# A change to a kernel

A Trainium2 kernel in raw Bass. Each change is traced through the code before it is run; then its result is given, and at the end why.

## The inputs

From the reference program:

~~~python
D_MODEL = 1024
BATCH = 1
SEQ = 512
DEPTH = 2
NORM_EPS = 1e-6
ROPE_BASE = 10000.0
RW_HEADS = 4
RW_HEAD_DIM = 64
RW_DIM = RW_HEADS * RW_HEAD_DIM
RW_DECAY_RANK = 32
RW_A_RANK = 32
RW_V_RANK = 32
RW_GATE_RANK = 64
RW_GN_EPS = 64e-5
RW_IN = 3 * RW_DIM + RW_DECAY_RANK + RW_A_RANK + RW_GATE_RANK
RET_HEADS = 4
RET_HEAD_DIM = 64
RET_DIM = RET_HEADS * RET_HEAD_DIM
RET_CHUNK = 128
RET_IN = 4 * RET_DIM
MLA_HEADS = 8
MLA_NOPE = 64
MLA_ROPE = 32
MLA_V = 64
MLA_Q_RANK = 384
MLA_KV_RANK = 256
MLA_DIM = MLA_HEADS * MLA_V
MLA_IN = MLA_Q_RANK + MLA_KV_RANK + MLA_ROPE
ATTN_BLOCK = 128
IN_DIM = RW_IN + RET_IN + MLA_IN
MIX_DIM = RW_DIM + RET_DIM + MLA_DIM
D_FF = -(-(8 * D_MODEL) // (3 * 256)) * 256
N_EVEN = (DEPTH + 1) // 2
N_ODD = DEPTH // 2
RG_WIDTH = D_MODEL
RG_HEADS = 8
RG_HEAD_DIM = RG_WIDTH // RG_HEADS
RG_CONV = 4
RG_C = 8.0
RG_CONV_LEFT = 2
SC_WIDTH = D_MODEL
SC_CONV = 3
SC_CONV_LEFT = 1
EVEN_IN = 2 * RG_WIDTH + 4 * SC_WIDTH
GLA_HEADS = 4
def setup_inputs(seed=0):
    out = dict(first_inputs(seed))
    for name, value in second_inputs(seed + 1).items():
        if name != "x":
            out[name + "_2"] = value
    return out
def setup_inputs(seed=0):
    import zlib
    import numpy as np
    out = dict(_drawn_inputs(seed))
    spreads = {}
    factors = {'rw_gn_b': 3.125,
     'rw_v0': 28.192,
     'mla_q_norm': 3.71,
     'rg_gate_b_2': 8.0,
     'rw_v1': 6.404,
     'rw_v2': 6.641}
    for name, (base, spread) in spreads.items():
        noise = np.random.default_rng([zlib.crc32(name.encode()), seed]).standard_normal(out[name].shape)
        drawn = base * np.exp(spread * noise) if base else spread * noise
        out[name] = jnp.asarray(drawn.astype(out[name].dtype))
    for name, factor in factors.items():
        out[name] = (out[name] * factor).astype(out[name].dtype)
    return out
~~~

## The kernel

This version passes the check below. Parts that the changes do not touch are left out, as marked.

~~~python
from contextlib import ExitStack
import numpy as np
import concourse.bass as bass
from concourse import mybir
ALU = mybir.AluOpType
ACT = mybir.ActivationFunctionType
F32 = mybir.dt.float32
F32R = mybir.dt.float32r
I32 = mybir.dt.int32
AX_X = mybir.AxisListType.X
P = 128
D = 1024
T = 512
NT = T // P
# ... lines 15 to 18 left out
RW_DIM = RW_H * RW_HD
# ... lines 20 to 22 left out
RW_CHUNK = 64
NC = T // RW_CHUNK
# ... lines 25 to 37 left out
SLOTS = 2
SLOT = 2048
NEG = -3.0e38
LEVELS = (2, 4, 8, 16, 32)
# ... lines 42 to 45 left out
for _l in range(DEPTH):
    for _name, _n in (("attn_norm", DT), ("mu", RW_PA), ("w0", 2), ("a0", 2), ("k_k", 2), ("k_a", 2),
                      ("r_k", 2), ("gn_w", 2), ("gn_b", 2), ("v0", 2), ("q_norm", QT), ("kv_norm", KVT),
                      ("ffn_norm", DT)):
        _par(f"{_name}{_l}", _n)
_par("final_norm", DT)
for _name, _n in (("even_pre", DT), ("even_post", DT), ("conv_w", 4 * DT), ("conv_b", DT), ("gate_b", 4 * DT),
                  ("lam", 2 * DT), ("sc_w", 3 * DT), ("odd_pre", DT), ("odd_post", DT), ("b_gate", 2 * GLA_H),
                  ("gla_norm", 2)):
    _par(_name, _n)
NPAR = sum(c for _, c in PAR.values())
CON = {}
def _con(name, n):
    CON[name] = (sum(c for _, c in CON.values()), n)
_con("ident", P)
_con("ones", P)
# ... lines 62 to 71 stand in the diff
_con("carry", T)
NCON = sum(c for _, c in CON.values())
def constants():
    c = np.zeros((P, NCON), np.float32)
    def put(name, a):
        o, n = CON[name]
        c[:, o:o + n] = a
    i = np.arange(P)
    row, col = i[:, None], i[None, :]
    same = row // RW_CHUNK == col // RW_CHUNK
    put("ident", np.eye(P))
    put("ones", 1.0)
    put("ones64", same)
    rot = np.zeros((P, P))
# ... lines 86 to 90 left out
    put("rot_ret", rot)
    rot = np.zeros((P, MLA_ROPE))
# ... lines 93 to 95 left out
        else:
            rot[MLA_NOPE + m - 16, m] = 1.0
    put("rot_mla", rot)
    put("ident_heads", np.eye(P)[:, :RW_HD] + np.eye(P)[:, RW_HD:])
    put("upper", same & (row <= col))
# ... lines 101 to 110 stand in the diff
        np.float32(10000.0) ** (-(np.float32(2) * (i % 16).astype(np.float32)) / np.float32(32)),
    ], axis=1)
    put("inv_freq", inv)
    gap = np.arange(T)[None, :] - i[:, None]
    for h in range(RET_H):
        o, _ = CON["decay"]
        gamma = 1.0 - 2.0 ** (-5.0 - h)
        c[:, o + h * T:o + (h + 1) * T] = np.where(gap >= 0, gamma ** np.maximum(gap, 0), 0.0) * 64 ** -0.5
    put("carry", (np.arange(T) % GLA_CHUNK != 0)[None, :])
# ... lines 120 to 167 left out
        return np.concatenate([cols(w, s, P) for s in starts], axis=1)
# ... lines 169 to 212 left out
    return np.concatenate([out[name].ravel() for name, _ in slab_plan()])
def pack_gates(x):
    return np.ascontiguousarray(x["rg_gate_w_2"][0].reshape(4, DT, P, P).transpose(2, 1, 0, 3).reshape(P, DT, 4 * P))
def pack_params(x):
    a = np.zeros((P, NPAR), np.float32)
    def put(name, v):
        o, n = PAR[name]
        a[:, o:o + n] = v.reshape(n, P).T
    for l in range(DEPTH):
        for name, src in (("attn_norm", "attn_norm"), ("mu", "rw_mu"), ("w0", "rw_w0"), ("a0", "rw_a0"),
                          ("k_k", "rw_k_k"), ("k_a", "rw_k_a"), ("r_k", "rw_r_k"), ("gn_w", "rw_gn_w"),
                          ("gn_b", "rw_gn_b"), ("q_norm", "mla_q_norm"), ("kv_norm", "mla_kv_norm"),
                          ("ffn_norm", "ffn_norm")):
# ... lines 226 to 258 left out
        self.sem, self.value = None, 0
    def up(self, sem):
        self.given[id(sem)] = self.given.get(id(sem), 0) + 1
        self.sem, self.value = sem, self.given[id(sem)]
        return sem
    def next(self, sem, n=1):
        self.seen[id(sem)] = self.seen.get(id(sem), 0) + n
        return self.seen[id(sem)]
def two_blocks(nc, x_in, pos_in, slabs_in, par_in, small_in, gates_in, con_in, out):
    with ExitStack() as ctx:
        def sb(name, shape, dt=F32):
            return ctx.enter_context(nc.sbuf_tensor(name, shape, dt))
        def sem(name):
            return ctx.enter_context(nc.semaphore(name))
# ... lines 273 to 299 left out
        def A(t, n=1):
            return arena[:, t:t + n, :]
# ... lines 302 to 305 left out
        def cst(name):
            o, n = CON[name]
            return con[:, o:o + n]
# ... lines 309 to 320 left out
        psum_ready, act_released, dve_released = sem("psum_ready"), sem("act_released"), sem("dve_released")
        act_done, dve_done, pool_done = sem("act_done"), sem("dve_done"), sem("pool_done")
# ... lines 323 to 349 left out
        mix_ret_ready = sem("mix_ret_ready")
# ... lines 351 to 357 left out
        lower_off_ready = sem("lower_off_ready")
        inverse_ready = sem("inverse_ready")
        end_diagonal_ready = sem("end_diagonal_ready")
        transition_ready = sem("transition_ready")
        state_ready = sem("state_ready")
        outputs_ready = sem("outputs_ready")
# ... lines 364 to 415 left out
        def finished(key):
            return book[key][0] + 1
        def bank(key):
            return banks[book[key][0] % BANKS]
        def taken(key):
            _, who, count = book[key]
            return released[who], count
        block = ctx.enter_context(nc.Block())
        @block.tensor
        def _(pe):
            cnt = Count()
            def group(key, owner):
                n = len(order)
                if n >= BANKS:
                    _, who, count = book[order[n - BANKS]]
                    pe.wait_ge(released[who], count)
                owned[owner].append(key)
                book[key] = (n, owner, len(owned[owner]))
                order.append(key)
                return banks[n % BANKS]
# ... lines 436 to 483 left out
            def token_major(out, name, j, start, stop):
                high, low = split_slab(name)
                js = slice(j * P, (j + 1) * P)
# ... lines 487 to 513 left out
            def low_rank(l, n, r):
                w = small[:, LORA + l * RW_DIM:LORA + (l + 1) * RW_DIM]
                for hp in range(2):
                    gemm(("z", l, n, hp), "act", rows, [w[r, hp * P:(hp + 1) * P]], [A(16)[r, 0, :]])
# ... lines 518 to 585 left out
            def retention(l):
# ... lines 587 to 608 left out
                for hp in range(2):
                    pe.wait_ge(*taken(("ry", l, hp)))
                    gemm(("rss", l, hp), "act", rows, [cst("ones64")], [A(41 + hp)[:, 0, :]])
            def rwkv(l):
                pe.wait_ge(bonus_product_ready, cnt.next(bonus_product_ready))
                for hp in range(2):
                    gemm(("bonus", l, hp), "dve", rows, [cst("ones64")], [A(37 + hp)[:, 0, :]])
                pe.wait_ge(scan_inputs_ready, cnt.next(scan_inputs_ready))
                pe.wait_ge(values_ready, cnt.next(values_ready))
                for n, src in enumerate((14, 33, 35, 27)):
                    if src == 27:
                        pe.wait_ge(k_carried, cnt.next(k_carried))
                    for hp in range(2):
                        b = group(("tok", l, n, hp), "act")
                        for j in range(NT):
                            mm = pe.transpose(b[:, j * P:(j + 1) * P], A(src + hp)[:, 0, j * P:(j + 1) * P],
# ... lines 625 to 703 stand in the diff
                    for c0 in range(0, NC - 1, 2):
                        j = c0 // 2
                        for hp in range(2):
                            o = j * P + hp * 64
                            for n, (left, right) in enumerate(terms):
                                for e in range(2):
                                    hd = 2 * hp + e
                                    for c in range(c0, min(c0 + 2, NC - 1)):
                                        r = slice(64 * (c % 2), 64 * (c % 2) + 64)
                                        mm = pe.matmul(ways[c % 2][64 * e:64 * e + 64, o:o + 64], tokm(left, j, hd)[r],
# ... lines 714 to 751 stand in the diff
                    bk = group(("st", l, c), "dve")
                    for hp in range(2):
                        o = hp * 64
                        for e in range(2):
                            er = slice(64 * e, 64 * e + 64)
# ... lines 757 to 776 stand in the diff
                    gemm(("yvar", l, hp), "act", rows, [cst("ones64")], [A(51 + hp)[:, 0, :]])
            pe.wait_ge(ones_loaded, 16)
            for l in range(DEPTH):
                pair(f"in{l}_r", [("pa", l, 0), ("pa", l, 1)], ["dve"] * 2, parts_step, lambda: norm_sum(("attn", l)))
                pair(f"in{l}_k", [("pa", l, 2), ("pa", l, 3)], ["dve"] * 2)
# ... lines 782 to 806 left out
                for m in range(DT // 2):
                    w = out_weights(m)
                    bk = group(("o", l, m), "dve")
# ... lines 810 to 827 left out
                            split_gemm(("up", l, 0), "dve", split_tiles(both, DT * P, DT), fn_parts, parts_step)
# ... lines 829 to 857 left out
            for m in range(2):
                w = split_tiles(split_slab(f"even_out{m}"), 0, 2 * DT)
                bk = group(("eo", m), "act")
# ... lines 861 to 913 left out
            def gla_scores(hd):
                pe.wait_ge(gla_inputs_ready, cnt.next(gla_inputs_ready))
                for d in range(2):
                    b = group(("gs", hd, d), "dve")
                    for j in range(NT):
                        js = slice(j * P, (j + 1) * P)
                        mm = pe.matmul(b[:, js], gla_t(hd, d, 2)[:, js], gla_t(hd, d, 1)[:, js], start=(j == 0), stop=(j == NT - 1))
                    mm.then_inc(psum_ready, 1)
                for d in range(2):
                    b = group(("gkt", hd, d), "act")
                    for j in range(NT):
                        js = slice(j * P, (j + 1) * P)
# ... lines 926 to 931 left out
                for steps in GLA_PARTS:
                    ways = [group(("gkv", hd, d, steps), "dve") for d in range(2)]
# ... lines 934 to 942 left out
            def gla_outputs(hd):
# ... lines 944 to 946 left out
                for eh in range(2):
                    b = group(("go", hd, eh), "act")
                    for j in range(NT):
                        js = slice(j * P, (j + 1) * P)
# ... lines 951 to 974 left out
            for m in range(DT // 2):
                w = split_tiles(split_slab(f"odd_out{m // 2}"), (m % 2) * DT * P, DT)
                bk = group(("oo", m), "act")
# ... lines 978 to 992 left out
        def _(act):
            cnt = Count()
            f = act.activation
            def copy_out(key, dst, rows=slice(0, P), n=T, scale=1.0, func=ACT.Copy):
                act.wait_ge(psum_ready, finished(key))
                b = bank(key)
                f(dst, b[rows, 0:n], func, scale=scale).then_inc(cnt.up(act_released), 1)
# ... lines 1000 to 1005 left out
            def prepare(name):
                for n in range(len(splits), min(split_index[name] + 2, len(split_slabs))):
                    slab, cols = plan[slab_index[split_slabs[n]]]
                    at = slab_index[slab]
# ... lines 1010 to 1026 left out
            for l in range(DEPTH):
# ... lines 1028 to 1064 left out
                for n in range(2):
                    act.wait_ge(psum_ready, finished(("rv", l, n)))
                    b = bank(("rv", l, n))
                    for i in range(2):
                        ins = f(A(21 + n)[:, 0, i * 256:(i + 1) * 256], b[:, i * 256:(i + 1) * 256], ACT.Copy,
                                scale=rstd_token[:, 2 * n + i:2 * n + i + 1])
                        ins.then_inc(cnt.up(act_released if i else act_done), 1)
# ... lines 1072 to 1088 left out
                for n, (dst, bias) in enumerate(((25, "w0"), (29, "a0"))):
                    for hp in range(2):
                        act.wait_ge(psum_ready, finished(("z", l, n, hp)))
                        b = bank(("z", l, n, hp))
                        f(A(dst + hp)[:, 0, :], b[:, :], ACT.Sigmoid, bias=pr(f"{bias}{l}", hp)).then_inc(cnt.up(act_released), 1)
                act.wait_ge(praw_used, cnt.next(praw_used, 3))
                for u in range(MLA_H * NT):
# ... lines 1096 to 1101 left out
                    f(A(47 + u % 3)[:, 0, 0:n], b[:, 0:n], ACT.Exp, bias=stat[:, 1, u:u + 1],
                                 scale=MLA_SCALE, accum_out=stat[:, 2, u:u + 1]).then_inc(cnt.up(act_released), 1)
# ... lines 1104 to 1119 left out
                if l:
                    for hp in range(2):
                        act.wait_ge(psum_ready, finished(("vgate", l, hp)))
                        b = bank(("vgate", l, hp))
                        f(A(hp)[:, 0, :], b[:, :], ACT.Sigmoid, bias=pr(f"v0{l}", hp)).then_inc(cnt.up(act_released), 1)
                for hp in range(2):
                    act.wait_ge(psum_ready, finished(("ry", l, hp)))
                    b = bank(("ry", l, hp))
                    f(A(39 + hp)[:, 0, :], b[:, :], ACT.Copy).then_inc(cnt.up(act_done), 1)
                    f(A(41 + hp)[:, 0, :], b[:, :], ACT.Square).then_inc(cnt.up(act_released), 1)
# ... lines 1130 to 1132 left out
                prepare(f"out{l}_0")
                for n in range(4):
                    for hp in range(2):
                        dst = A((41, 43, 45, 47)[n], 2).rearrange("p a (j d) -> p (a j) d", d=RW_DIM)
                        act.wait_ge(psum_ready, finished(("tok", l, n, hp)))
# ... lines 1138 to 1154 stand in the diff
                        dst = A(to, 2).rearrange("p a (j d) -> p (a j) d", d=RW_DIM)
                        f(dst[:, :, hp * P:(hp + 1) * P], b[:, :].rearrange("p (j d) -> p j d", d=P), ACT.Copy).then_inc(cnt.up(act_released), 1)
                for n in range(2):
                    copy_out(("Nc", l, n), A(27 + n)[:, 0, 0:(4 - n) * P], n=(4 - n) * P)
                for k in MIX_ORDER[0:4]:
# ... lines 1160 to 1168 stand in the diff
                for hp in range(2):
                    deviation(("yvar", l, hp), A(51 + hp)[:, 0, :], RW_HD, 1)
                act.wait_ge(mix_rw_ready, cnt.next(mix_rw_ready))
                for k in MIX_ORDER[6:8]:
                    high(MIX_HIGH[k], A(k)[:, 0, :])
# ... lines 1174 to 1211 left out
            def recurrence(m):
                for d in range(2):
                    for g in range(2):
# ... lines 1215 to 1218 left out
                        f(A(26 + 2 * d + g)[:, 0, :], b[:, :], ACT.Sigmoid,
                                     bias=pr("gate_b", (d * 2 + g) * DT + m)).then_inc(cnt.up(act_released), 1)
# ... lines 1221 to 1260 left out
            for m in range(DT):
                act.wait_ge(residual_ready, cnt.next(residual_ready))
                f(R(HN_HIGHS[m]), h[:, m, :], ACT.Copy, scale=pr("odd_pre", m)).then_inc(cnt.up(high_ready), 1)
# ... lines 1264 to 1284 left out
            for n in range(4):
# ... lines 1286 to 1292 left out
                for jj in range(2):
                    act.wait_ge(psum_ready, finished(("gv", n, jj)))
                    b = bank(("gv", n, jj))
                    dst = A(8 + 4 * jj, 4).rearrange("p (i a) d -> p i (a d)", i=2)
# ... lines 1297 to 1344 left out
        def _(dve):
# ... lines 1346 to 1383 left out
            def prepare(name):
                for n in range(len(splits), min(split_index[name] + 2, len(split_slabs))):
                    slab, cols = plan[slab_index[split_slabs[n]]]
                    at = slab_index[slab] % SLOTS
# ... lines 1388 to 1435 left out
            for l in range(DEPTH):
# ... lines 1437 to 1482 left out
                for m in range(RW_PA):
# ... lines 1484 to 1488 left out
                    dst = A(10 + m)[:, 0, :]
# ... lines 1490 to 1579 left out
                for hp in range(2):
                    dve.wait_ge(*taken(("z", l, 0, hp)))
                    dve.tensor_tensor_scan(A(27 + hp)[:, 0, :], cst("carry"), A(25 + hp)[:, 0, :], 0.0, MUL, ADD).then_inc(cnt.up(dve_done), 1)
                dve.wait_ge(cnt.sem, cnt.value)
                tt(A(25, 2), A(27, 2), A(25, 2), SUB).then_inc(cnt.up(decay_summed), 1)
                for u in range(MLA_H * NT + 3):
                    if u < MLA_H * NT:
# ... lines 1587 to 1590 left out
                        tt(diag, diag, cst("causal"), ADD).then_inc(cnt.up(dve_done), 1)
# ... lines 1592 to 1596 left out
                    if 0 <= w < MLA_H * NT:
# ... lines 1598 to 1602 left out
                        cp(A(50 + w % 2)[:, 0, 0:n], b[:, 0:n]).then_inc(cnt.up(dve_released), 1)
                        dve.reciprocal(stat[:, 3, w:w + 1], stat[:, 2, w:w + 1]).then_inc(cnt.up(dve_done), 1)
                    w = u - 3
                    if w >= 0:
# ... lines 1607 to 1611 left out
                        ts(A(43 + i)[:, 0, hd * 64:(hd + 1) * 64], b[:, 0:64], stat[:, 3, w:w + 1], None,
                                      MUL).then_inc(cnt.up(dve_released), 1)
# ... lines 1614 to 1647 left out
                for hp in range(2):
                    off = 0
                    for j in range(NT):
                        n = T - j * P
                        for hd in (2 * hp, 2 * hp + 1):
                            dve.wait_ge(psum_ready, finished(("rs", l, hd, j)))
                            b = bank(("rs", l, hd, j))
                            dst = flat(43 + 5 * hp, 5)[:, (hd % 2) * 1280 + off:(hd % 2) * 1280 + off + n]
                            tt(dst, b[:, 0:n], con[:, o + hd * T:o + hd * T + n], MUL).then_inc(cnt.up(dve_released), 1)
# ... lines 1657 to 1662 left out
                for hp in range(2):
# ... lines 1664 to 1666 left out
                    dve.wait_ge(cnt.sem, cnt.value)
                    tt(A(2 + hp)[:, 0, :], y, A(23 + hp)[:, 0, :], MUL).then_inc(cnt.up(mix_ret_ready if hp else dve_done), 1)
                dve.wait_ge(values_ready, cnt.next(values_ready))
                for hp in range(2):
                    dve.wait_ge(psum_ready, finished(("bonus", l, hp)))
                    b = bank(("bonus", l, hp))
                    tt(A(37 + hp)[:, 0, :], b[:, :], v_(hp), MUL).then_inc(cnt.up(dve_released), 1)
                prepare(f"out{l}_0")
                def bc(name):
# ... lines 1676 to 1705 stand in the diff
                    dve.wait_ge(psum_ready, finished(("G", l, 1)))
                    width = (NC - 1 + 1 - n) // 2 * P
                    tt(A(49 + n)[:, 0, 0:width], bank(("G", l, n))[:, 0:width], A(51 + n)[:, 0, 0:width],
# ... lines 1709 to 1731 stand in the diff
                    tt(new, bank(("st", l, c))[:, 0:P], A(27 + c % 2)[:, 0, c // 2 * P:(c // 2 + 1) * P],
                       ADD).then_inc(cnt.up(dve_released), 1)
                    dve.wait_ge(cnt.sem, cnt.value)
                    cp(stat[:, 0, 0:1], stat[:, 1, 0:1]).then_inc(cnt.up(state_ready), 1)
                    if c in fillers:
                        fillers[c]()
                for k in MIX_ORDER[0:6]:
                    low(k, A(k)[:, 0, :], MIX_HIGH[k])
                for hp in range(2):
# ... lines 1741 to 1743 left out
                    stt(y, b[:, :], -1.0 / RW_HD, y, MUL, ADD).then_inc(cnt.up(dve_released), 1)
# ... lines 1745 to 1760 left out
                for half in range(2):
                    for j in range(half * FH, (half + 1) * FH):
# ... lines 1763 to 1771 left out
                        tt(a, A(j % 2)[:, 0, :], b[:, :], MUL).then_inc(cnt.up(dve_released), 1)
# ... lines 1773 to 1777 left out
                    if half == 0:
                        for m in range(DT):
# ... lines 1780 to 1782 left out
                            tt(h[:, m, :], h[:, m, :], b[:, :], ADD).then_inc(cnt.up(dve_released), 1)
# ... lines 1784 to 1918 left out
            def gla_states(hd):
# ... lines 1920 to 1932 left out
                for parts in (GLA_PARTS[0:2], GLA_PARTS[2:4]):
# ... lines 1934 to 1940 left out
                    for step in sorted({step for steps in parts for step in steps}):
                        dve.wait_ge(cnt.sem, cnt.value)
                        for d in range(2):
                            c = step if d == 0 else NC - 1 - step
                            fresh, last = kv[d, step]
# ... lines 1946 to 1950 left out
                            if last:
                                ins.then_inc(cnt.up(dve_released), 1)
# ... lines 1953 to 2002 left out
        def _(pool):
            cnt = Count()
            pool.wait_ge(con_loaded, 16)
            for l in range(DEPTH):
                pool.wait_ge(krope_ready, cnt.next(krope_ready))
                pool.wait_ge(psum_ready, finished(("rv", l, 1)))
                src = A(30)[64:96]
                pool.tensor_copy(A(31, 8)[64:96], src.broadcast_to((32, 8, T))).then_inc(cnt.up(krope_spread), 1)
# ... lines 2011 to 2013 left out
                if l:
# ... lines 2015 to 2017 left out
                    pool.tensor_tensor(first, first, gate, ALU.mult).then_inc(cnt.up(pool_done), 1)
# ... lines 2019 to 2025 left out
                pool.tensor_tensor(A(12, 2), A(12, 2), A(35, 2), ALU.mult).then_inc(cnt.up(k_decayed), 1)
                pool.wait_ge(r_decayed, cnt.next(r_decayed))
                pool.wait_ge(cnt.sem, cnt.value)
                chunked = lambda t: A(t, 2).rearrange("p a (c t) -> p (a c) t", t=RW_CHUNK)
# ... lines 2030 to 2044 stand in the diff
                    eye = cst("ident_heads")[:, None, None, :].broadcast_to((P, NT, 2, RW_HD))
                    ends = decay_end[:, :, n::2].rearrange("p a j -> p j a")[:, :, :, None].broadcast_to((P, NT, 2, RW_HD))
                    pool.tensor_tensor(diagonal, eye, ends, ALU.mult).then_inc(cnt.up(end_diagonal_ready if n else pool_done), 1)
            total = A(8)[:, 0, :]
# ... lines 2049 to 2056 left out
        @block.sync
        def _(sp):
# ... lines 2059 to 2064 left out
            at = 0
            for n, (name, cols) in enumerate(plan):
# ... lines 2067 to 2072 left out
                src = slabs_in[at:at + P * cols].rearrange("(p n) -> p n", p=P)
                sp.dma_start(ring[:, n % SLOTS, 0:cols], src).then_inc(slab_loaded[n % SLOTS], 16)
# ... lines 2075 to 2109 left out
~~~

## The check

Each version is built for the chip and then run in the instruction-level simulator with its race detector on. The run must end, and the outputs must be finite and agree with the reference within bounds. A version can fail by a data race, a semaphore race, a deadlock, NaN or inf, wrong values, a read of memory that it has not written, or a refusal by the build. The simulator fills memory that was never written with NaN and refuses most reads of bytes that still belong to an earlier tile.

## Change 1, to the kernel above

~~~diff
--- before.py
+++ after.py
@@ -62,10 +62,12 @@
 _con("inv_freq", 2)
 FIRST_CON = 2 * P + 2
 for _name in ("ones64", "rot_ret", "upper", "upper_strict", "lower", "lower_strict",
-              "upper_pair", "lower_pair", "causal"):
+              "causal"):
     _con(_name, P)
+for _name in ("own_upper", "own_upper_strict", "own_upper_pair", "own_lower_pair"):
+    _con(_name, RW_CHUNK)
 for _b in LEVELS:
-    _con(f"lower_off{_b}", P)
+    _con(f"lower_off{_b}", RW_CHUNK)
 _con("ident_heads", RW_HD)
 _con("rot_mla", MLA_ROPE)
 _con("decay", RET_H * T)
@@ -101,10 +103,13 @@
     put("upper_strict", same & (row < col))
     put("lower", same & (row >= col))
     put("lower_strict", same & (row > col))
-    put("upper_pair", (row // 2 == col // 2) & (row < col))
-    put("lower_pair", (row // 2 == col // 2) & (row > col))
+    at, to = (i % RW_CHUNK)[:, None], np.arange(RW_CHUNK)[None, :]
+    put("own_upper", at <= to)
+    put("own_upper_strict", at < to)
+    put("own_upper_pair", (at // 2 == to // 2) & (at < to))
+    put("own_lower_pair", (at // 2 == to // 2) & (at > to))
     for b in LEVELS:
-        put(f"lower_off{b}", (row // (2 * b) == col // (2 * b)) & (row // b > col // b))
+        put(f"lower_off{b}", (at // (2 * b) == to // (2 * b)) & (at // b > to // b))
     put("causal", np.where(col <= row, 0.0, NEG))
     inv = np.stack([
         np.float32(10000.0) ** (-(np.float32(2) * (i % 32).astype(np.float32)) / np.float32(64)),
@@ -625,79 +630,69 @@
                                               cst("ident"))
                         mm.then_inc(psum_ready, 1)
                 Af, Bf, Kf, Rf = 33, 29, 12, 10
-                def gram(name, owner, left, right, hp):
-                    pair_of = [group((name, l, hp, e), owner) for e in range(2)]
-                    for j in range(NT):
-                        for e, b in enumerate(pair_of):
-                            r = slice(64 * e, 64 * e + 64)
-                            mm = pe.matmul(b[:, j * P:(j + 1) * P], A(left + hp)[r, 0, j * P:(j + 1) * P],
-                                           A(right + hp)[r, 0, j * P:(j + 1) * P], start=(j == 0), stop=(j == NT - 1))
-                            if j == NT - 1:
-                                mm.then_inc(psum_ready, 1)
+                def rows_of(s):
+                    return slice(64 * s, 64 * s + 64)
+                def block(hp, j):
+                    return slice(hp * 256 + j * 64, hp * 256 + j * 64 + 64)
+                def gram(name, owner, left, right):
+                    heads = [group((name, l, e), owner) for e in range(2)]
+                    for hp in range(2):
+                        for j in range(NT):
+                            for e in range(2):
+                                for s in range(2):
+                                    c = slice((2 * j + s) * 64, (2 * j + s + 1) * 64)
+                                    mm = pe.matmul(heads[e][rows_of(s), block(hp, j)], A(left + hp)[rows_of(e), 0, c],
+                                                   A(right + hp)[rows_of(e), 0, c], start=(hp == 0 and j == 0),
+                                                   stop=(hp == 1 and j == NT - 1))
+                    mm.then_inc(psum_ready, 2)
+                def blocks(name, owner, left, right):
+                    bk = group(name, owner)
+                    for hp in range(2):
+                        for j in range(NT):
+                            for s in range(2):
+                                at = (rows_of(s), 0, block(hp, j))
+                                mm = pe.matmul(bk[rows_of(s), block(hp, j)], A(left)[at], A(right)[at],
+                                               start=(hp == 0 and j == 0), stop=(hp == 1 and j == NT - 1))
+                    mm.then_inc(psum_ready, 1)
                 def tokm(t, j, hd):
                     return flat(t, 2)[:, j * RW_DIM + hd * 64:j * RW_DIM + (hd + 1) * 64]
-                for hp in range(2):
-                    gram("L", "act", Af, Bf, hp)
-                    gram("N", "dve", Bf, Af, hp)
-                    gram("M", "dve", Kf, Af, hp)
-                    if hp == 0:
-                        low_rank(l, 2, slice(64, 128))
-                    Xt, X, Lo, T1 = A(23, 2), A(21, 2), A(19, 2), A(49, 2)
-                    for n, b in enumerate(LEVELS):
-                        pe.wait_ge(lower_off_ready, cnt.next(lower_off_ready))
-                        for e in range(2):
-                            if n:
-                                pe.wait_ge(*taken(("Xt", l, hp, n - 1, e)))
-                            else:
-                                pe.wait_ge(inverse_ready, cnt.next(inverse_ready))
-                            bk = group(("T1", l, hp, n, e), "act")
-                            for j in range(NT):
-                                js = slice(j * P, (j + 1) * P)
-                                mm = pe.matmul(bk[:, js], Lo[:, e, js], Xt[:, e, js], start=(j == 0), stop=(j == 3))
-                            mm.then_inc(psum_ready, 1)
-                        for e in range(2):
-                            pe.wait_ge(*taken(("T1", l, hp, n, e)))
-                            if n:
-                                pe.wait_ge(*taken(("X", l, hp, n - 1, e)))
-                            bk = group(("Xt", l, hp, n, e), "dve")
-                            for j in range(NT):
-                                js = slice(j * P, (j + 1) * P)
-                                mm = pe.matmul(bk[:, js], X[:, e, js], T1[:, e, js], start=(j == 0), stop=(j == 3))
-                            mm.then_inc(psum_ready, 1)
-                            if n < len(LEVELS) - 1:
-                                bk = group(("X", l, hp, n, e), "dve")
-                                for j in range(NT):
-                                    js = slice(j * P, (j + 1) * P)
-                                    mm = pe.matmul(bk[:, js], T1[:, e, js], X[:, e, js], start=(j == 0), stop=(j == 3))
-                                mm.then_inc(psum_ready, 1)
-                    for e in range(2):
-                        pe.wait_ge(*taken(("Xt", l, hp, len(LEVELS) - 1, e)))
-                    bk = group(("MV", l, hp), "act")
-                    pe.wait_ge(*taken(("tok", l, 0, 1)))
+                def by_token(name, left, right, hp):
+                    bk = group((name, l, hp), "act")
                     for j in range(NT):
                         for e in range(2):
-                            js = slice(j * P, (j + 1) * P)
                             c0 = j * P + e * 64
-                            mm = pe.matmul(bk[:, c0:c0 + 64], A(51 + e)[:, 0, js], tokm(41, j, 2 * hp + e),
-                                           start=(j == 0 and e == 0), stop=(j == 3 and e == 1))
+                            for s in range(2):
+                                mm = pe.matmul(bk[rows_of(s), c0:c0 + 64], A(left + e)[rows_of(s), 0, block(hp, j)],
+                                               right(j, e)[rows_of(s)], start=(j == 0 and e == 0), stop=(j == 3 and e == 1))
                     mm.then_inc(psum_ready, 1)
-                    bk = group(("W", l, hp), "act")
-                    for j in range(NT):
-                        for e in range(2):
-                            js = slice(j * P, (j + 1) * P)
-                            c0 = j * P + e * 64
-                            mm = pe.matmul(bk[:, c0:c0 + 64], Xt[:, e, js], tokm(43, j, 2 * hp + e),
-                                           start=(j == 0 and e == 0), stop=(j == 3 and e == 1))
-                    mm.then_inc(psum_ready, 1)
-                    pe.wait_ge(*taken(("MV", l, hp)))
-                    bk = group(("U", l, hp), "act")
-                    for j in range(NT):
-                        for e in range(2):
-                            js = slice(j * P, (j + 1) * P)
-                            c0 = j * P + e * 64
-                            mm = pe.matmul(bk[:, c0:c0 + 64], Xt[:, e, js], A(35 + hp)[:, 0, c0:c0 + 64],
-                                           start=(j == 0 and e == 0), stop=(j == 3 and e == 1))
-                    mm.then_inc(psum_ready, 1)
+                gram("L", "act", Af, Bf)
+                gram("N", "dve", Bf, Af)
+                gram("M", "dve", Kf, Af)
+                low_rank(l, 2, slice(64, 128))
+                last = len(LEVELS) - 1
+                for n in range(len(LEVELS)):
+                    for e in range(2):
+                        pe.wait_ge(lower_off_ready, cnt.next(lower_off_ready))
+                        if n:
+                            pe.wait_ge(*taken(("Xt", l, n - 1, e)))
+                        else:
+                            pe.wait_ge(inverse_ready, cnt.next(inverse_ready))
+                        blocks(("T1", l, n, e), "act", 19 + e, 23 + e)
+                    for e in range(2):
+                        pe.wait_ge(*taken(("T1", l, n, e)))
+                        if n:
+                            pe.wait_ge(*taken(("X", l, n - 1, e)))
+                        blocks(("Xt", l, n, e), "dve", 21 + e, 49 + e)
+                        if n < last:
+                            blocks(("X", l, n, e), "dve", 49 + e, 21 + e)
+                    if n < 2:
+                        pe.wait_ge(*taken(("tok", l, 0, 1)))
+                        by_token("MV", 51, lambda j, e: tokm(41, j, 2 * n + e), n)
+                for e in range(2):
+                    pe.wait_ge(*taken(("Xt", l, last, e)))
+                for hp in range(2):
+                    by_token("W", 23, lambda j, e: tokm(43, j, 2 * hp + e), hp)
+                    by_token("U", 23, lambda j, e: A(35 + hp)[:, 0, j * P + e * 64:j * P + e * 64 + 64], hp)
                 state = flat(14, 3)
                 def chunk_products(name, owner, terms):
                     ways = [group((name, l, n), owner) for n in range(2)]
@@ -714,38 +709,38 @@
                                                        tokm(right, j, hd)[r], start=(c < 2 and hp == 0 and n == 0),
                                                        stop=(c + 2 >= NC - 1 and hp == 1 and n == len(terms) - 1))
                     mm.then_inc(psum_ready, 2)
-                def own_scores(name, left, hp):
-                    gram(name, "dve", left, Rf, hp)
-                def read_keys(hp):
-                    bk = group(("read", l, hp), "dve")
+                def read_keys():
+                    ways = [group(("read", l, s), "dve") for s in range(2)]
                     for e in range(2):
-                        pe.wait_ge(*taken(("RB", l, hp, e)))
-                    for j in range(NT):
-                        js = slice(j * P, (j + 1) * P)
-                        for e in range(2):
-                            mm = pe.matmul(bk[64 * e:64 * e + 64, js], tokm(25, j, 2 * hp + e), A(17 + 2 * hp + e)[:, 0, js],
-                                           start=(j == 0), stop=(j == NT - 1))
-                    mm.then_inc(psum_ready, 1)
+                        pe.wait_ge(*taken(("RB", l, e)))
+                    for hp in range(2):
+                        for j in range(NT):
+                            for s in range(2):
+                                for e in range(2):
+                                    mm = pe.matmul(ways[s][rows_of(e), block(hp, j)], tokm(25, j, 2 * hp + e)[rows_of(s)],
+                                                   A(17 + e)[rows_of(s), 0, block(hp, j)], start=(hp == 0 and j == 0),
+                                                   stop=(hp == 1 and j == NT - 1))
+                    mm.then_inc(psum_ready, 2)
                 outputs_of = []
                 def own_outputs(hp):
-                    bk = group(("y", l, hp), "act")
-                    outputs_of.append(bk)
-                    for e in range(2):
-                        pe.wait_ge(*taken(("RK", l, hp, e)))
+                    if hp == 0:
+                        outputs_of.extend(group(("y", l, s), "act") for s in range(2))
+                        for e in range(2):
+                            pe.wait_ge(*taken(("RK", l, e)))
                     for j in range(NT):
-                        js = slice(j * P, (j + 1) * P)
-                        for src, scores in ((31, 17), (41, 21)):
-                            for e in range(2):
-                                mm = pe.matmul(bk[64 * e:64 * e + 64, js], tokm(src, j, 2 * hp + e),
-                                               A(scores + 2 * hp + e)[:, 0, js], start=(j == 0 and src == 31), stop=False)
-                    mm.then_inc(psum_ready, 1)
+                        for src, scores in ((31, 17), (41, 19)):
+                            for s in range(2):
+                                for e in range(2):
+                                    mm = pe.matmul(outputs_of[s][rows_of(e), block(hp, j)], tokm(src, j, 2 * hp + e)[rows_of(s)],
+                                                   A(scores + e)[rows_of(s), 0, block(hp, j)],
+                                                   start=(hp == 0 and j == 0 and src == 31), stop=False)
+                    if hp:
+                        mm.then_inc(psum_ready, 2)
                 pe.wait_ge(*taken(("U", l, 1)))
                 chunk_products("G", "dve", ((25, 45),))
                 chunk_products("Nc", "act", ((45, 31), (47, 41)))
-                for hp in range(2):
-                    own_scores("RB", Bf, hp)
-                fillers = {1: lambda: own_scores("RK", Kf, 0), 2: lambda: own_scores("RK", Kf, 1), 3: lambda: read_keys(0),
-                           4: lambda: read_keys(1), 5: lambda: own_outputs(0), 6: lambda: own_outputs(1)}
+                gram("RB", "dve", Bf, Rf)
+                fillers = {1: lambda: gram("RK", "dve", Kf, Rf), 3: read_keys}
                 pe.wait_ge(transition_ready, cnt.next(transition_ready))
                 for c in range(1, NC - 1):
                     pe.wait_ge(state_ready, cnt.next(state_ready))
@@ -757,20 +752,24 @@
                             mm = pe.matmul(bk[er, o:o + 64], A(49 + c % 2)[er, 0, c // 2 * P + o:c // 2 * P + o + 64],
                                            state[er, c * P + o:c * P + o + 64], start=(hp == 0), stop=(hp == 1))
                     mm.then_inc(psum_ready, 1)
-                    fillers[c]()
-                for hp in range(2):
-                    pe.wait_ge(*taken(("read", l, hp)))
+                    if c in fillers:
+                        fillers[c]()
+                for hp in range(2):
+                    own_outputs(hp)
+                for s in range(2):
+                    pe.wait_ge(*taken(("read", l, s)))
                 pe.wait_ge(state_ready, cnt.next(state_ready))
-                for hp, bk in enumerate(outputs_of):
-                    for c in range(1, NC):
-                        cs = slice(c * 64, (c + 1) * 64)
+                for c in range(1, NC):
+                    for hp in range(2):
                         for e in range(2):
-                            er = slice(64 * e, 64 * e + 64)
-                            mm = pe.matmul(bk[er, cs], state[er, c * P + hp * 64:c * P + (hp + 1) * 64],
-                                           A(Rf + hp)[er, 0, cs], start=False, stop=(c == NC - 1))
-                    mm.then_inc(outputs_ready, 1)
-                for hp in range(2):
-                    pe.wait_ge(*taken(("y", l, hp)))
+                            er = rows_of(e)
+                            mm = pe.matmul(outputs_of[c % 2][er, block(hp, c // 2)], state[er, c * P + hp * 64:c * P + (hp + 1) * 64],
+                                           A(Rf + hp)[er, 0, c * 64:(c + 1) * 64], start=False,
+                                           stop=(c >= NC - 2 and hp == 1))
+                mm.then_inc(outputs_ready, 2)
+                for hp in range(2):
+                    for s in range(2):
+                        pe.wait_ge(*taken(("y", l, s)))
                     gemm(("ymean", l, hp), "dve", rows, [cst("ones64")], [A(49 + hp)[:, 0, :]])
                 for hp in range(2):
                     pe.wait_ge(y_squares_ready, cnt.next(y_squares_ready))
@@ -1138,17 +1137,17 @@
                         b = bank(("tok", l, n, hp))
                         f(dst[:, :, hp * P:(hp + 1) * P], b[:, :].rearrange("p (j d) -> p j d", d=P),
                                      ACT.Copy).then_inc(cnt.up(act_released), 1)
-                for hp in range(2):
+                for e in range(2):
+                    copy_out(("L", l, e), A(17 + e)[:, 0, :])
+                act.wait_ge(mix_ret_ready, cnt.next(mix_ret_ready))
+                for i in range(2):
+                    copy_out(("z", l, 2, i), A(39 + i)[:, 0, :])
+                for n in range(len(LEVELS)):
                     for e in range(2):
-                        copy_out(("L", l, hp, e), A(17 + e)[:, 0, :])
-                    if hp == 0:
-                        act.wait_ge(mix_ret_ready, cnt.next(mix_ret_ready))
-                        for i in range(2):
-                            copy_out(("z", l, 2, i), A(39 + i)[:, 0, :])
-                    for n in range(len(LEVELS)):
-                        for e in range(2):
-                            copy_out(("T1", l, hp, n, e), A(49 + e)[:, 0, :])
-                    copy_out(("MV", l, hp), A(35 + hp)[:, 0, :])
+                        copy_out(("T1", l, n, e), A(49 + e)[:, 0, :])
+                    if n < 2:
+                        copy_out(("MV", l, n), A(35 + n)[:, 0, :])
+                for hp in range(2):
                     for name, to in (("W", 25), ("U", 31)):
                         act.wait_ge(psum_ready, finished((name, l, hp)))
                         b = bank((name, l, hp))
@@ -1160,9 +1159,11 @@
                     high(MIX_HIGH[k], A(k)[:, 0, :])
                 for k in MIX_ORDER[4:6]:
                     high(MIX_HIGH[k], A(k)[:, 0, :])
-                for hp in range(2):
+                for s in range(2):
                     act.wait_ge(outputs_ready, cnt.next(outputs_ready))
-                    copy_out(("y", l, hp), A(49 + hp)[:, 0, :])
+                    b = bank(("y", l, s))
+                    dst = A(49, 2).rearrange("p h (j s t) -> p (h j) s t", s=2, t=RW_CHUNK)
+                    f(dst[:, :, s, :], b[:, :].rearrange("p (j t) -> p j t", t=RW_CHUNK), ACT.Copy).then_inc(cnt.up(act_released), 1)
                 for hp in range(2):
                     act.wait_ge(*taken(("ymean", l, hp)))
                     f(A(51 + hp)[:, 0, :], A(49 + hp)[:, 0, :], ACT.Square).then_inc(cnt.up(y_squares_ready), 1)
@@ -1676,30 +1677,33 @@
                     return cst(name)[:, None, :].broadcast_to((P, NT, P))
                 def four(ap):
                     return ap.rearrange("p (j t) -> p j t", t=P)
-                for hp in range(2):
-                    Xt, X = A(23, 2), A(21, 2)
+                def own(name):
+                    return cst(name)[:, None, :].broadcast_to((P, NC, RW_CHUNK))
+                def eight(ap):
+                    return ap.rearrange("p (j t) -> p j t", t=RW_CHUNK)
+                Xt, X = A(23, 2), A(21, 2)
+                for e in range(2):
+                    dve.wait_ge(psum_ready, finished(("N", l, 1)))
+                    b = bank(("N", l, e))
+                    tt(eight(Xt[:, e, :]), eight(b[:, :]), own("own_upper_pair"), MUL).then_inc(cnt.up(dve_released), 1)
+                    dve.wait_ge(*taken(("L", l, e)))
+                    tt(eight(X[:, e, :]), eight(A(17 + e)[:, 0, :]), own("own_lower_pair"), MUL).then_inc(cnt.up(dve_done), 1)
+                dve.wait_ge(cnt.sem, cnt.value)
+                for e in range(2):
+                    tt(eight(X[:, e, :]), eight(X[:, e, :]), own("ident_heads"), ADD).then_inc(cnt.up(dve_done), 1)
+                    tt(eight(Xt[:, e, :]), eight(Xt[:, e, :]), own("ident_heads"), ADD).then_inc(cnt.up(inverse_ready), 1)
+                for e in range(2):
+                    dve.wait_ge(psum_ready, finished(("M", l, 1)))
+                    b = bank(("M", l, e))
+                    tt(eight(A(51 + e)[:, 0, :]), eight(b[:, :]), own("own_upper_strict"), MUL).then_inc(cnt.up(dve_released), 1)
+                for n in range(len(LEVELS)):
                     for e in range(2):
-                        dve.wait_ge(psum_ready, finished(("N", l, hp, e)))
-                        b = bank(("N", l, hp, e))
-                        tt(four(Xt[:, e, :]), four(b[:, :]), bc("upper_pair"), MUL).then_inc(cnt.up(dve_released), 1)
-                        dve.wait_ge(*taken(("L", l, hp, e)))
-                        tt(four(X[:, e, :]), four(A(17 + e)[:, 0, :]), bc("lower_pair"), MUL).then_inc(cnt.up(dve_done), 1)
-                    dve.wait_ge(cnt.sem, cnt.value)
-                    for e in range(2):
-                        tt(four(X[:, e, :]), four(X[:, e, :]), bc("ident"), ADD).then_inc(cnt.up(dve_done), 1)
-                        tt(four(Xt[:, e, :]), four(Xt[:, e, :]), bc("ident"), ADD).then_inc(cnt.up(inverse_ready), 1)
-                    for e in range(2):
-                        dve.wait_ge(psum_ready, finished(("M", l, hp, e)))
-                        b = bank(("M", l, hp, e))
-                        tt(four(A(51 + e)[:, 0, :]), four(b[:, :]), bc("upper_strict"), MUL).then_inc(cnt.up(dve_released), 1)
-                    for n in range(len(LEVELS)):
-                        for e in range(2):
-                            for which, M in (("Xt", Xt), ("X", X))[:1 if n == len(LEVELS) - 1 else 2]:
-                                if n:
-                                    dve.wait_ge(*taken((which, l, hp, n - 1, e)))
-                                dve.wait_ge(psum_ready, finished((which, l, hp, n, e)))
-                                b = bank((which, l, hp, n, e))
-                                tt(M[:, e, :], M[:, e, :], b[:, :], ADD).then_inc(cnt.up(dve_released), 1)
+                        for which, M in (("Xt", Xt), ("X", X))[:1 if n == len(LEVELS) - 1 else 2]:
+                            if n:
+                                dve.wait_ge(*taken((which, l, n - 1, e)))
+                            dve.wait_ge(psum_ready, finished((which, l, n, e)))
+                            b = bank((which, l, n, e))
+                            tt(M[:, e, :], M[:, e, :], b[:, :], ADD).then_inc(cnt.up(dve_released), 1)
                 state = flat(14, 3)
                 dve.wait_ge(end_diagonal_ready, cnt.next(end_diagonal_ready))
                 for n in range(2):
@@ -1709,23 +1713,21 @@
                        ADD).then_inc(cnt.up(dve_released), 1)
                 dve.wait_ge(cnt.sem, cnt.value)
                 cp(stat[:, 0, 0:1], stat[:, 1, 0:1]).then_inc(cnt.up(transition_ready), 1)
-                def own_scores(name, hp):
-                    to = {"RB": 17, "RK": 21}[name]
+                def own_scores(name, to):
                     for e in range(2):
-                        dve.wait_ge(psum_ready, finished((name, l, hp, e)))
-                        b = bank((name, l, hp, e))
-                        tt(four(A(to + 2 * hp + e)[:, 0, :]), four(b[:, :]), bc("upper"), MUL).then_inc(cnt.up(dve_released), 1)
-                def read_keys(hp):
-                    dve.wait_ge(psum_ready, finished(("read", l, hp)))
-                    r = A(10 + hp)[:, 0, :]
-                    tt(r, r, bank(("read", l, hp))[:, :], ADD).then_inc(cnt.up(dve_released), 1)
-                fillers = {1: lambda: own_scores("RK", 0), 2: lambda: own_scores("RK", 1), 3: lambda: read_keys(0),
-                           4: lambda: read_keys(1)}
+                        dve.wait_ge(psum_ready, finished((name, l, 1)))
+                        b = bank((name, l, e))
+                        tt(eight(A(to + e)[:, 0, :]), eight(b[:, :]), own("own_upper"), MUL).then_inc(cnt.up(dve_released), 1)
+                def read_keys():
+                    r = A(10, 2).rearrange("p h (j s t) -> p (h j) s t", s=2, t=RW_CHUNK)
+                    for s in range(2):
+                        dve.wait_ge(psum_ready, finished(("read", l, 1)))
+                        tt(r[:, :, s, :], r[:, :, s, :], eight(bank(("read", l, s))[:, :]), ADD).then_inc(cnt.up(dve_released), 1)
+                fillers = {1: lambda: own_scores("RK", 19), 3: read_keys}
                 for n in range(2):
                     dve.wait_ge(*taken(("Nc", l, n)))
                 cp(state[:, P:2 * P], A(27)[:, 0, 0:P]).then_inc(cnt.up(state_ready), 1)
-                for hp in range(2):
-                    own_scores("RB", hp)
+                own_scores("RB", 17)
                 for c in range(1, NC - 1):
                     dve.wait_ge(psum_ready, finished(("st", l, c)))
                     new = state[:, (c + 1) * P:(c + 2) * P]
@@ -2030,15 +2032,16 @@
                 end = decay_end[:, :, :].rearrange("p a c -> p (a c)")[:, :, None].broadcast_to((P, 2 * NC, RW_CHUNK))
                 pool.tensor_tensor(chunked(27), chunked(12), end, ALU.mult).then_inc(cnt.up(k_carried), 1)
                 pool.wait_ge(cnt.sem, cnt.value)
-                for hp in range(2):
-                    pool.wait_ge(*taken(("L", l, hp, 1)))
-                    for n, b in enumerate(LEVELS):
+                for n, b in enumerate(LEVELS):
+                    mask = cst(f"lower_off{b}")[:, None, :].broadcast_to((P, NC, RW_CHUNK))
+                    for e in range(2):
                         if n:
-                            pool.wait_ge(psum_ready, finished(("T1", l, hp, n - 1, 1)))
-                        mask = cst(f"lower_off{b}")[:, None, :].broadcast_to((P, 2 * NT, P))
-                        pool.tensor_tensor(A(19, 2).rearrange("p e (j t) -> p (e j) t", t=P),
-                                                  A(17, 2).rearrange("p e (j t) -> p (e j) t", t=P), mask,
-                                                  ALU.mult).then_inc(cnt.up(lower_off_ready), 1)
+                            pool.wait_ge(psum_ready, finished(("T1", l, n - 1, e)))
+                        else:
+                            pool.wait_ge(*taken(("L", l, e)))
+                        pool.tensor_tensor(A(19 + e)[:, 0, :].rearrange("p (j t) -> p j t", t=RW_CHUNK),
+                                           A(17 + e)[:, 0, :].rearrange("p (j t) -> p j t", t=RW_CHUNK), mask,
+                                           ALU.mult).then_inc(cnt.up(lower_off_ready), 1)
                 pool.wait_ge(psum_ready, finished(("MV", l, 1)))
                 for n in range(2):
                     diagonal = A(51 + n)[:, 0, :].rearrange("p (j a d) -> p j a d", a=2, d=RW_HD)
~~~

### Trace

**Step 1, inventory.**
- Constants: `upper_pair`/`lower_pair` go. `own_upper`, `own_upper_strict`, `own_upper_pair`, `own_lower_pair` and the `lower_off{b}` masks become 64 wide.
- PE: `gram`, `blocks`, `by_token` work on 64x64 chunk blocks, packed at `hp*256 + j*64`, partitions 64s. The banks of `gram` and `blocks` are keyed by e, and both hp share them. `MV` moves to levels 0 and 1, `W`/`U` follow the levels.
- PE: `read` and `y` are keyed by s. `own_outputs` moves behind the `st` loop. `outputs_ready` rises by 2 once.
- ACT: copy order, and a strided copy of `y` into `A(49, 2)`.
- DVE: masks through `eight`/`own`; RB goes to 17-18, RK to 19-20, `read` is added with stride.
- Pool: `lower_off_ready` per level and e.

**Step 2, constants.** `at` is i%64 and `to` is 0..63, so `own_upper` is at<=to in each 64-partition half. `lower_off32` keeps at//32 > to//32. `ident_heads` holds eye[:, :64]+eye[:, 64:], 1 where i%64 equals the column, which is the identity needed by `own("ident_heads")`. Each `put` writes width 64 into width 64. Constants shrink by 2·128+5·128−9·64 = 320 columns, so space falls.

**Step 3, gram banks.** First trip hp=0, j=0: e=0,s=0 writes `heads[0][0:64, 0:64]` from chunk 0; s=1 writes `heads[0][64:128, 0:64]` from chunk 1; e=1 does so in the other bank. `start` is true for each bank and partition half exactly once, first there. The Trainium skill's PSUM page says a start clears the bits of the bank by the written quadrants, so the halves do not clear each other. Last trip hp=1, j=3 covers columns 448:512, chunks 6 and 7. Row tile e always writes bank e, so no two row tiles share a bank.

**Step 4, one increment of 2.** `mm.then_inc(psum_ready, 2)` sits on e=1,s=1. Can bank 0 be read early? Both groups are counted by that last matmul, and matmuls complete in program order per the skill's TensorE page. `finished(("L", l, 0))` is met only by this jump.

**Step 5, `blocks`.** Row tile s writes partition half s of one bank. Two row tiles in one bank is suspicious, but the measured collision is on one bank and quadrant; halves 0:64 and 64:128 share no quadrant. The product Lo.T @ Xt per chunk equals the former block diagonal one, since the former masks (`row // 2 == col // 2`, `row // (2 * b) == col // (2 * b)`) kept only entries within one chunk.

**Step 6, release orders.** ACT groups on PE: L0, L1, z0, z1, T1(0,0), T1(0,1), MV0, T1(1,0), T1(1,1), MV1, T1(2..4), W0, U0, W1, U1, Nc, y0, y1. ACT's copies run in exactly that order. DVE groups: N0, N1, M0, M1, then Xt, X per e, last level Xt only, G, RB, st1, RK, st2, st3, read0, read1, st4. The DVE loop matches, since its filler runs after st1 and st3. Counts agree.

**Step 7, removed waits.** `U` reads `A(35 + hp)` without the former wait on `taken(MV)`. ACT copies MV1 before T1(2,0), and PE waits `taken(("T1", l, 4, e))`, a higher count of `act_released`. Covered. `MV` at n=0 reads `A(51+e)` without the final Xt wait. With L0 as 0, M0 and M1 are 4 and 5; X(0,1) is group 13. With eight banks `group` waits for group 5, M1, before MV0 is issued; fewer banks would put the wait on a later group, Xt(0,1) at 12 having waited on M1 already for seven. Line `pe.wait_ge(released[who], count)` closes it. `BANKS` itself is left out, though PSUM has eight banks.

**Step 8, deadlock.** Pool gives 10 `lower_off_ready` per layer, PE takes 10. Level 0 needs `taken(L)` only; level n needs T1(n-1,e), issued before. `inverse_ready` is given twice, taken twice. T1(0,0) reuses L0, Xt(0,0) reuses N0, Xt(0,1) reuses M0, all released before DVE enters its level loop. Later, y0 reuses RK1, long released. No cycle appears.

**Step 9, overwrites.** Pool rewrites `A(19+e)` after T1(n-1,e) finished. ACT rewrites `A(49+e)` after T1(n,e), behind X(n-1,e) on PE. DVE changes Xt(e) after Xt(n,e) finished; X(n,e) reads only T1 and X. RB overwrites 17-18 after Pool's last read, which PE consumed via `lower_off_ready`. RK overwrites 19-20 after the last T1. Pool's diagonal in 51-52 waits for MV1 finished. Clean.

**Step 10, `read` and `y` layout.** `ways[s][rows_of(e), block(hp, j)]` holds chunk 2j+s. DVE's view `p h (j s t) -> p (h j) s t` has h stride 512 = 4·128, so it merges; index hp*4+j matches the bank. `A(10)` is updated after `read` finished, behind RB and RK on PE, and the state pass waits on both `taken(read)`. ACT's `y` view is the same layout. `own_outputs` pairs 31 with 17 (RB) and 41 with 19 (RK); RK's release implies RB's.

**Step 11, state pass.** c=1: bank 1, columns block(hp,0). c=4: bank 0, block(hp,2). c=7: bank 1, block(hp,3). Chunk 0 gets no state. Bits are set by `own_outputs`, so `start=False` adds. `outputs_ready` is 2 after the last matmul; ACT waits 1 then 2, both met by one increment.

**Step 12, row tiles across the passes.** `own_outputs(1)` ends with row tile 1 writing bank 1, both halves; the state pass then writes bank 1, half 0, from row tile 0. Between them stand waits on `read` and on `state_ready`, neither of which proves those matmuls complete. The skill warns that different row tiles overlapping in one bank and quadrant can collide. Formerly the first pass used all 128 rows. Only this seam is exposed: within each pass a bank's half keeps one row tile. Whether the race detector models this between two PE instructions is not shown; in-order completion preserves the sum. It stays an open risk.

**Step 13, forecast.** Layout, counts, and removed waits all close. The riskiest new access with a closing line is `MV` reading 51-52, closed by the wait in `group`. The remaining doubt is the seam of step 12. A pass is forecast.

Verdict before the run: it passes the check (chance of passing: 81 in 100).

### Result

The version failed with a data race.

~~~text
PsumBankConflict: PSUM bank conflict (core 0): PE WRITE(bank5) and the earlier PE WRITE(bank5) both use PSUM bank 5, partitions 0-31, and nothing orders them: the earlier instruction is PE instruction #1814 and engine PE is only synchronized with PE instructions through #1751. PSUM collision: two Tensor Engine matmuls from different row tiles (stationary operands at SBUF partitions 64 and 0, tiling mode 64x64) write the same PSUM bank quadrant (partitions 0-63 and 0-63) without ordering. The PE array runs different row tiles of one tiling mode concurrently; on trn2 this is NRT error 1004 (PSUM_COLLISION) at 4 or more fp32 columns per matmul and silently wrong sums at 1-2 columns.
Prior Instruction I-2350 :  PE Matmult out=[dt.float32@bank5_set+448:[[512, 64], [1, 64]]] in=[dt.float32@arena_set+1746880:[[27136, 64], [1, 64]], dt.float32@arena_set+1758592:[[27136, 64], [1, 64]]] start_tensor_calc=False stop_tensor_calc=False tile_size=(64, 64) tile_position=(64, 0) 
Current Instruction I-2355 :  PE Matmult wait:S[state_ready]>=7 out=[dt.float32@bank5_set:[[512, 64], [1, 64]]] in=[dt.float32@arena_set+5184:[[27136, 64], [1, 64]], dt.float32@arena_set+7296:[[27136, 64], [1, 64]]] start_tensor_calc=False stop_tensor_calc=False tile_size=(64, 64) tile_position=(0, 0) 
~~~

## Trying a fix

Step 12 found this fault. Instruction #1814 is `own_outputs(1)`, row tile 64, columns from 448 of bank5; I-2355 is the state pass at c=1, row tile 0. PE must wait for `("y", l, 1)` once before that pass, which also covers bank 0 at c=2.

~~~diff
--- before.py
+++ after.py
@@ -759,4 +759,5 @@
                 for s in range(2):
                     pe.wait_ge(*taken(("read", l, s)))
+                pe.wait_ge(psum_ready, finished(("y", l, 1)))
                 pe.wait_ge(state_ready, cnt.next(state_ready))
                 for c in range(1, NC):
~~~

The last matmul of `own_outputs(1)` raises `psum_ready` by 2. The two `y` groups are the newest in `order`, so `finished(("y", l, 1))` is exactly the count reached there, and PE has issued every increment already: no deadlock and no changed count. The other printed groups keep one row tile per bank half. The risk is a later fault that this stop hid, in the `y` copy or layer 1. Chance of passing: 86 in 100.

The patched version passed the check.

The run confirms the cause: one wait orders the state pass behind `own_outputs` in both banks and both layers, and nothing hidden showed. A chip did not run the patched version. The wait cures the fault and gives up only the overlap of that pass's start with the last own matmuls. Running `own_outputs` as a filler at c=5 would likewise order it through `("st", l, 6)` and `state_ready`, which no run shown tested.

## Why change 1 failed

The deciding rule is on the Trainium skill's PSUM page: different row tiles of one tiling mode must not write one bank and quadrant at the same time, and software has to order them. Before the change `tokm(src, j, 2 * hp + e)` was unsliced, so the own pass used all 128 rows and was no row tile of the same mode as the state pass.

A chip can be harmed. Where the two matmuls overlap, at 64 columns, the PSUM page gives error 1004.

The trace in hindsight. Step 12 found the place and let it go: "in-order completion preserves the sum". That was assumed. The PSUM page reports an error or silently wrong sums for two row tiles in one bank quadrant, and program order is no protection there. Step 12 had itself shown that neither wait covers the last matmuls, so the code and that page sufficed to forecast a failure, without knowing how the detector is built.

Its "Only this seam is exposed" is right about the place, but it names bank 1, half 0 alone. Bank 0, half 1 has the same mismatch, from row tile 0 to row tile 1 at c=2, e=1, and the one wait of the patched version covers both. Step 11 checked columns, bits and counts of this pass but not row tiles. The counts in steps 2, 7 and 8 hold on recount.

To carry over. When full-height matmuls are split into row tiles, list for each PSUM bank and quadrant which row tile writes it in each successive pass. Where the tile changes within one tiling mode, look for a wait or an explicit drain that proves the earlier matmuls complete, because TensorE program order is not enough there.
